# A change to a kernel

A Trainium2 kernel in raw Bass. Each change is traced through the code before it is run; then its result is given, and at the end why.

## The inputs

From the reference program:

~~~python
D_MODEL = 1024
BATCH = 1
SEQ = 1024
DEPTH = 2
CHUNK = 64
HEAD_DIM = 64
N_MIXERS = 2
SWA_Q_HEADS = 16
SWA_KV_HEADS = 4
SWA_WINDOW = 128
SWA_WIN_CHUNKS = SWA_WINDOW // CHUNK
FOX_HEADS = 16
FOX_QBLOCK = 128
D_FF = -(-8 * D_MODEL // (3 * 256)) * 256
ROPE_THETA = 10000.0
RMS_EPS = 1e-6
NEG_INF = -1e30
N_A_LAYERS = (DEPTH + 1) // 2
N_B_LAYERS = DEPTH // 2
kernel_name = "hybrid_swa_sink_fox_trunk"
_drawn_inputs = setup_inputs
def setup_inputs(seed: int = 0) -> dict:
    key = jax.random.key(seed)
    ks = jax.random.split(key, 16)
    f32 = jnp.float32
    D = D_MODEL
    swa_in_w = (SWA_Q_HEADS + 2 * SWA_KV_HEADS) * HEAD_DIM
    fox_in_w = 3 * FOX_HEADS * HEAD_DIM + FOX_HEADS
    x = jax.random.normal(ks[0], (BATCH, SEQ, D), f32)
    norm_mix = 1.0 + 0.05 * jax.random.normal(ks[1], (DEPTH, D), f32)
    norm_ffn = 1.0 + 0.05 * jax.random.normal(ks[2], (DEPTH, D), f32)
    swa_w_in = jax.random.normal(ks[3], (N_A_LAYERS, D, swa_in_w), f32) * D ** -0.5
    swa_sinks = jax.random.normal(ks[4], (N_A_LAYERS, SWA_Q_HEADS), f32)
    swa_w_out = jax.random.normal(ks[5], (N_A_LAYERS, SWA_Q_HEADS * HEAD_DIM, D), f32) * (SWA_Q_HEADS * HEAD_DIM) ** -0.5
    fox_w_in = jax.random.normal(ks[6], (N_B_LAYERS, D, fox_in_w), f32) * D ** -0.5
    fox_f_bias = (jnp.linspace(1.0, 6.0, FOX_HEADS, dtype=f32)[None, :]
                  + 0.1 * jax.random.normal(ks[7], (N_B_LAYERS, FOX_HEADS), f32))
    fox_w_out = jax.random.normal(ks[8], (N_B_LAYERS, FOX_HEADS * HEAD_DIM, D), f32) * (FOX_HEADS * HEAD_DIM) ** -0.5
    ffn_w_gate_up = jax.random.normal(ks[9], (DEPTH, D, 2 * D_FF), f32) * D ** -0.5
    ffn_w_down = jax.random.normal(ks[10], (DEPTH, D_FF, D), f32) * D_FF ** -0.5
    norm_final = 1.0 + 0.05 * jax.random.normal(ks[11], (D,), f32)
    return {"x": x, "norm_mix": norm_mix, "norm_ffn": norm_ffn,
            "swa_w_in": swa_w_in, "swa_sinks": swa_sinks, "swa_w_out": swa_w_out,
            "fox_w_in": fox_w_in, "fox_f_bias": fox_f_bias, "fox_w_out": fox_w_out,
            "ffn_w_gate_up": ffn_w_gate_up, "ffn_w_down": ffn_w_down,
            "norm_final": norm_final}
def setup_inputs(seed=0):
    import zlib
    import numpy as np
    out = dict(_drawn_inputs(seed))
    spreads = {}
    factors = {'swa_sinks': 8.0}
    for name, (base, spread) in spreads.items():
        noise = np.random.default_rng([zlib.crc32(name.encode()), seed]).standard_normal(out[name].shape)
        drawn = base * np.exp(spread * noise) if base else spread * noise
        out[name] = __import__('jax').numpy.asarray(drawn.astype(out[name].dtype))
    for name, factor in factors.items():
        out[name] = (out[name] * factor).astype(out[name].dtype)
    return out
~~~

## The kernel

This version passes the check below. Parts that the changes do not touch are left out, as marked.

~~~python
import numpy as np
from contextlib import ExitStack
import concourse.bass as bass
from concourse import mybir
FP32 = mybir.dt.float32
F32R = mybir.dt.float32r
BF16 = mybir.dt.bfloat16
ALU = mybir.AluOpType
ACT = mybir.ActivationFunctionType
AX = mybir.AxisListType
P = 128
SEQ = 1024
D = 1024
KD = D // P
TT = SEQ // P
HALF = SEQ // 2
HD = 64
CHUNK = 64
# ... lines 19 to 21 left out
D_FF = 2816
FT = D_FF // P
# ... lines 24 to 27 left out
KH = KD // 2
# ... lines 29 to 34 left out
def trunk(nc, x, norm_mix, norm_ffn, swa_w_in, swa_sinks, swa_w_out, fox_w_in, fox_f_bias, fox_w_out,
          w_gate_up, w_down, norm_final, rope, masks, out):
    ctx = ExitStack()
    with ctx:
        base = (nc.sbuf_base + 63) // 64 * 64
        def at(name, kib, shape, dt=FP32):
            return nc.alloc_sbuf_tensor_at(name, shape, dt, offset=base + int(kib * 1024))
# ... lines 42 to 76 left out
        sq_lin = [at(f"sq_lin{i}", 108 + 2 * i, [P, HALF]) for i in range(2)]
        sq_ffn = [at(f"sq_ffn{i}", 92 + 2 * i, [P, HALF]) for i in range(2)]
        cum_all = [at(f"cum_all{i}", (56, 28, 192)[i], [P, SEQ]) for i in range(3)]
        gate_out = [at(f"gate_out{i}", 4 * i, [P, SEQ]) for i in range(2)]
        hid_out = [at(f"hid_out{i}", 8 + 4 * i, [P, SEQ]) for i in range(2)]
        a_raw = [at(f"a_raw{i}", 32 + 8 * i, [P, 2, KD, P]) for i in range(2)]
        a_sum = [at(f"a_sum{i}", 48 + 2 * i, [P, KH, P]) for i in range(4)]
# ... lines 84 to 102 stand in the diff
        SET_AT = (124, 132, 116, 172, 140, 148)
        set_hi = [at(f"set_hi{i}", k, [P, SEQ], F32R) for i, k in enumerate(SET_AT)]
        set_lo = [at(f"set_lo{i}", k + 4, [P, SEQ], F32R) for i, k in enumerate(SET_AT)]
        set_full = [at(f"set_full{i}", k + 4, [P, SEQ]) for i, k in enumerate(SET_AT)]
        d_even = [at(f"d_even{w}", 32 + 4 * w, [P, KD, P]) for w in range(4)]
        d_odd = [[at(f"d_odd{g}{w}", (108, 92)[g] + 4 * w, [P, KD, P]) for w in range(4)] for g in range(DG)]
        d_diff = [at(f"d_diff{i}", 84 + 2 * i, [P, KH, P]) for i in range(2)]
        d_full = [at(f"d_full{i}", B_LO[i], [P, KH, HALF]) for i in range(4)]
        t_out = at("t_out", 16, [P, 4, HALF])
# ... lines 112 to 151 left out
        def sem(name):
            return ctx.enter_context(nc.semaphore(name))
        w_loaded = [sem(f"w_loaded{i}") for i in range(2)]
        w_high = sem("w_high")
        w_split = sem("w_split")
        mm_done = sem("mm_done")
# ... lines 158 to 173 left out
        nat_done = sem("nat_done")
        sd_done = sem("sd_done")
        newton = sem("newton")
        diag_done = sem("diag_done")
        bc_done = sem("bc_done")
        rstd_ready = sem("rstd_ready")
# ... lines 180 to 199 left out
        prod_b = sem("prod_b")
        p1_kept = sem("p1_kept")
        p5_kept = sem("p5_kept")
        p57_kept = sem("p57_kept")
# ... lines 204 to 210 stand in the diff
        n_done = sem("n_done")
        t_dve = sem("t_dve")
        b_high = sem("b_high")
        b_low = sem("b_low")
# ... lines 215 to 230 left out
        x_stored = sem("x_stored")
# ... lines 232 to 242 left out
        def wait(eng, s, value):
            if not (isinstance(value, int) and value <= 0):
                eng.wait_ge(s, value)
        NP = 7
# ... lines 247 to 256 left out
        NORM_SEQ = {(0, None): 0, (1, 0): 1, (1, 1): 2, (2, None): 3, (3, 0): 4, (3, 1): 5, (4, None): 6}
# ... lines 258 to 267 left out
        def prod_at(r, i):
            return (prod_a, 2 * r + i + 1) if i < 2 else (prod_b, 5 * r + i - 1)
        def prod_bank(q, i):
            return bank[4 * q + P_BANK[i]]
# ... lines 272 to 299 left out
        def half(h):
            return slice(h * HALF, (h + 1) * HALF)
# ... lines 302 to 362 left out
        NEWTON_STEPS = 6
# ... lines 364 to 422 left out
        def _(sp):
            def load_w(c, p, src, n=KD, into=w_raw):
                wait(sp, w_split, c - 1)
# ... lines 426 to 430 left out
            def load_out(c0, view, layer):
                sp.wait_ge(mm_done, 2 * (c0 + 1))
# ... lines 433 to 436 left out
            def load_heads(a, u, b):
                wait(sp, a.max_done, 2 * a.steps * (u - 1))
# ... lines 439 to 447 left out
            def load_cum(a, u):
                for e in range(2):
                    wait(sp, a.max_done, a.count(u - 1, e, a.steps - 1) + 1)
                    sp.dma_start(fox_cum(u, e)[:, :], cum_scr[bass.ds(2 * u + e, 1), :].to_broadcast([P, SEQ]))\
                        .then_inc(cum_in[e], 16)
            def load_v(a, u, b):
                wait(sp, a.pv_done, a.groups * (u - 1))
                sp.dma_start(fox_v_of(b)[:, :, :], fox_v[bass.ds(u * P, P), :, :]).then_inc(a.v_in[b], 16)
            def swap_halves(c):
                sp.wait_ge(evac_done, 2 * c + 2)
                wait(sp, c_ready, c)
# ... lines 459 to 473 left out
            def load_a(layer, j, q):
                r = FT * layer + j
                wait(sp, a_low, NP * (r - 1))
                sp.dma_start(a_raw[q][:, 0, :, :], strip(gu_view[layer], j)).then_inc(a_loaded[q], 16)
                sp.dma_start(a_raw[q][:, 1, :, :], strip(gu_view[layer], FT + j)).then_inc(a_loaded[q], 16)
            def store_hid(layer, j, q):
                sp.wait_ge(hid_done, 2 * (FT * layer + j + 1))
                sp.dma_start(hid_scr[:, bass.ds(j, 1), :], hid_out[q][:, :].unsqueeze(1)).then_inc(hid_stored[q], 16)
            def store_t(layer, i):
                sp.wait_ge(t_made, 4 * (KH * DG * layer + i + 1))
# ... lines 484 to 501 left out
            def load_down(layer, c0, stored_x):
# ... lines 503 to 511 left out
                def load_block(n):
# ... lines 513 to 519 left out
                    if (m := d_last_use(n)) is None:
                        sp.wait_ge(*prod_at(last, D_SLOT[n]))
# ... lines 522 to 526 left out
                def load_d(m):
                    load_w(c0 + m, m % 2, view[:, KD * DG:FT, m * P:(m + 1) * P], D_REST, dw_raw)
                def load_x(i):
                    sp.dma_start(x_t[:, 2 * i:2 * i + 2, :], x_scr[:, 2 * i:2 * i + 2, :]).then_inc(x_ffn[i], 16)
                sp.wait_ge(a_low, NP * last)
                for w in range(2):
                    load_even(0, w)
                sp.wait_ge(x_stored, stored_x)
                sp.wait_ge(t_stored, 16 * KH * DG * (layer + 1))
                load_x(2)
                store_hid(layer, FT - 2, 0)
                sp.wait_ge(a_low, NP * (last + 1))
                for w in range(2, 4):
# ... lines 540 to 550 stand in the diff
                load_x(1)
                sp.wait_ge(*prod_at(last, 6))
                for w in range(4):
                    load_odd(1, w)
                for n in range(4, DSTEPS):
# ... lines 556 to 576 left out
            def attention_loads(a):
                if a.fox:
                    sp.wait_ge(gate_stored, 16)
                    sp.wait_ge(stored[0], 16 * FOX_H + 16)
                    sp.wait_ge(x_stored, 16 * (2 * KD + 1))
                    load_pair(a, 0, 0)
                sp.wait_ge(mm_done, 2 * (C_O1 if a.fox else C_O0))
# ... lines 584 to 630 left out
            sp.wait_ge(x_stored, 16)
# ... lines 632 to 638 left out
            sp.wait_ge(w_split, C_A1 + 2)
# ... lines 640 to 656 left out
        def _(pool):
            nc.gpsimd.memset(ones[:, :], 1.0).then_inc(ones_ready, 1)
            def norm_probs(a, u, e, s):
# ... lines 660 to 668 left out
                else:
                    sc = swa_score[sl][:, :].rearrange("p (b w) -> p b w", b=4)
                    nc.gpsimd.tensor_tensor(sc, sc, inv_l[sl][:, :].unsqueeze(2).to_broadcast([P, 4, P]),
                                            ALU.mult).then_inc(a.norm_done, 1)
# ... lines 673 to 685 left out
            def weight_sums(r, q):
                pool.wait_ge(a_loaded[q], 16 * (r - q) + 32)
                a00, a01 = a_block(q, 0), a_block(q, 1)
                a10, a11 = a_raw[q][:, 1, 0:KH, :], a_block(q, 6)
                for n, (dst, in0, in1, op) in enumerate(((0, a10, a11, ALU.add), (1, a00, a10, ALU.subtract),
                                                         (2, a_sum[0][:, :, :], a00, ALU.subtract),
                                                         (3, a01, a_sum[2][:, :, :], ALU.subtract))):
                    wait(pool, a_low, NP * (r - 1) + 3 + n)
# ... lines 694 to 699 stand in the diff
                        weight_sums(FT * layer + 2 * i + q, q)
            def down_sums(layer):
                base, last = DP * layer, FT * layer + FT - 1
                pool.wait_ge(a_low, NP * (last + 1))
                for g in range(DG):
                    for i in (2, 3, 4, 5):
                        for w in range(4):
                            even, odd = d_even[w], d_odd[g][w]
                            before = base + 28 * g + w
                            if i == 2:
# ... lines 710 to 713 left out
                                dst, in0, in1, op = a_sum[w][:, :, :], k_half(odd, 0), k_half(odd, 1), ALU.add
# ... lines 715 to 717 left out
                            elif i == 4:
# ... lines 719 to 722 left out
                                else:
                                    pool.wait_ge(c_done, 4 * (last + 1))
# ... lines 725 to 731 left out
            def sum_squares_out(g):
                used = SQ_USED[g]
                for j in range(2 * KD):
# ... lines 735 to 738 left out
                    wait(pool, sq_used, used)
                    if m == 0:
                        nc.gpsimd.tensor_copy(ssq_ffn[:, half(h)], sq_ffn[j % 2][:, :]).then_inc(sq_used, 1)
# ... lines 742 to 745 left out
            def sum_squares(g):
                def pair(i, first):
                    for p in range(2):
                        for h in range(2):
# ... lines 750 to 752 left out
                            if first and p == 0:
                                nc.gpsimd.tensor_copy(ssq_lin[:, half(h)], sq_lin[h][:, :]).then_inc(sq_used, 1)
# ... lines 755 to 760 left out
            def rope_cosine(c):
                pool.wait_ge(evac_done, 2 * c + 2)
                wait(pool, c_ready, c)
                nc.gpsimd.tensor_tensor(rope_part[:, :], rope_in_part[c % 2][:, :], rope_cos[:, :], ALU.mult).then_inc(cos_done, 1)
            def scale_weights(c):
                pool.wait_ge(w_loaded[c % 2], 8 * (c - c % 2) + 16)
                nc.gpsimd.tensor_tensor(w_raw[c % 2][:, :, :], w_raw[c % 2][:, :, :],
                                        gains[:, 0, :].unsqueeze(2).to_broadcast([P, KD, P]), ALU.mult).then_inc(w_scaled, 1)
# ... lines 769 to 788 left out
        def _(act):
            def high(c, p):
# ... lines 791 to 794 left out
                wait(act, mm_done, 2 * c - 2)
                nc.scalar.activation(w_hi[p][:, :, :], w_raw[p][:, :, :], ACT.Copy).then_inc(w_high, 1)
            def d_high(c, p, n=D_REST):
                act.wait_ge(w_loaded[p], 8 * (c - p) + 16)
                wait(act, mm_done, 2 * c - 2)
                nc.scalar.activation(dw_hi[p][:, 0:n, :], dw_raw[p][:, 0:n, :], ACT.Copy).then_inc(w_high, 1)
            def norm_root(k, part=None):
                if k == 0:
                    act.wait_ge(start_sum, TT)
                else:
                    act.wait_ge(nat_done, NORM_SEQ[k, part])
# ... lines 806 to 808 left out
            def norm_spread(k, part=None):
                rstd = rstd_ffn if k % 2 else rstd_lin
                for h in range(2) if part is None else (part,):
                    act.wait_ge(bc_done, 2 * k + h + 1)
                    nc.scalar.activation(rstd[:, half(h)], bank[6 + h], ACT.Copy).then_inc(rstd_ready, 1)
            def part_high_of(p, before, scale, s, value):
                act.wait_ge(s, value)
                wait(act, stored[p], 16 * (before - p))
                nc.scalar.activation(part_hi[p][:, :], work_c[:, :], ACT.Copy, scale=scale).then_inc(part_high, 1)
            def value_copy(p, n, into, before=None):
                if before is not None:
                    act.wait_ge(stored[p], before)
                for h in range(2):
                    act.wait_ge(part_t, 2 * n + h + 1)
                    nc.scalar.activation(into[p][:, half(h)], bank[4 + h], ACT.Copy).then_inc(value_high, 1)
# ... lines 824 to 848 left out
            def probs_high(a, u, e, s):
# ... lines 850 to 853 left out
                wait(act, a.pv_done, a.groups * u + g - 1)
# ... lines 855 to 861 left out
                else:
                    nc.scalar.activation(swa_p[par][:, :], tb, ACT.Copy).then_inc(a.p_act, 1)
            def result_high(a, u, e, s):
                g = a.group(s)
                act.wait_ge(a.pv_done, a.groups * u + g + 1)
                if a.fox:
                    apart(act)
                    nc.scalar.activation(o_hi[g // 2][:, bass.ds(u, 1), g % 2 * 2 * P:(g % 2 + 1) * 2 * P],
                                         bank[O_BANK][:, 0:2 * P].unsqueeze(1), ACT.Copy).then_inc(a.oh_done, 1)
                else:
                    nc.scalar.activation(swa_out(o_hi, u, s), swa_result(), ACT.Copy).then_inc(a.oh_done, 1)
# ... lines 873 to 896 left out
            def update_out(c0, g, layer):
                k, r0 = g + 1, FT * layer
                for j in range(2 * KD):
# ... lines 900 to 903 left out
                    if j == KD + 1:
                        act.wait_ge(nat_done, NORM_SEQ[k, 0])
                    elif j >= 2:
                        act.wait_ge(sq_used, SQ_USED[g] + j - 1 - (1 if j > KD + 1 else 0))
                    nc.scalar.activation(sq_ffn[j % 2][:, :], x_t[:, m, half(h)], ACT.Square).then_inc(sq_done, 1)
                    if h:
                        act.dma_start(x_scr[:, m, :], x_t[:, m, :]).then_inc(x_stored, 16)
                    if 0 <= j - 2 < NP:
                        weight_high(r0, 0, j - 2)
                    if j == KD + 1:
# ... lines 914 to 924 stand in the diff
                    for p in range(2):
                        c, m = c0 + 2 * i + p, 2 * i + p
                        for h in range(2):
                            act.wait_ge(evac_done, 2 * c + h + 1)
                            apart(act)
                            dst = (h_hi if c_next else x_fin)[:, bass.ds(m, 1), half(h)]
                            nc.scalar.activation(dst, x_t[:, bass.ds(m, 1), half(h)], ACT.Copy,
                                                 scale=gains[:, k + 1, bass.ds(m, 1)]).then_inc(hi_done, 1)
                            squares(m, k, h)
                        if c_next:
                            act.dma_start(x_scr[:, bass.ds(m, 1), :], x_t[:, bass.ds(m, 1), :]).then_inc(x_stored, 16)
# ... lines 936 to 942 left out
            def weight_high(r, q, i):
                if i in S_OF:
                    act.wait_ge(a_summed, 4 * r + i - 1)
                elif i != 1:
                    act.wait_ge(a_loaded[q], 16 * (r - q) + 32)
                wait(act, *prod_at(r - 1, i))
                nc.scalar.activation(a_hi[i][:, :, :], a_block(q, i), ACT.Copy).then_inc(a_high, 1)
            def scaled(dst, k, kh, h):
                for j in range(KH):
                    m = KH * kh + j
                    last = nc.scalar.activation(dst[:, j, :], x_t[:, m, half(h)], ACT.Copy, scale=gains[:, k, m:m + 1])
                return last
            def block_high(layer, k, i):
                if i == 1:
# ... lines 957 to 966 stand in the diff
                    act.wait_ge(t_dve, 4 * layer + {2: 1, 3: 3, 4: 2, 6: 4}[i])
                nc.scalar.activation(b_hi[i][:, :, :], (b_full[i] if i else n00)[:, :, :], ACT.Copy).then_inc(b_high, 1)
            def set_part_high(layer, k):
                act.wait_ge(set_in[k], 16 * (layer + 1))
                nc.scalar.activation(set_hi[k][:, :], set_full[k][:, :], ACT.Copy).then_inc(set_high, 1)
            def down_weight_high(layer, c):
                g, i, w = d_split(c)
                if c >= NP:
                    act.wait_ge(d_prod, DP * layer + c - NP + 1)
                else:
                    act.wait_ge(*prod_at(FT * layer + FT - 1, c))
# ... lines 978 to 983 left out
                nc.scalar.activation(a_hi[c % NP][:, :, :], d_operand(g, i, w), ACT.Copy).then_inc(d_ahigh, 1)
            def down_block_high(layer, n):
                act.wait_ge(d_block_in[n % 4], d_loads(layer, n))
                nc.scalar.activation(b_hi[D_SLOT[n]][:, :, :], d_full[D_SLOT[n]][:, :, :], ACT.Copy).then_inc(d_bhigh, 1)
            def down_act(layer, c0):
                for c in range(DP):
                    if c % 4 == 2 and c // 4 + 2 < DSTEPS:
                        down_block_high(layer, c // 4 + 2)
                    if c + NP < DP:
                        down_weight_high(layer, c + NP)
                    if c in D_SET_TICK:
                        set_part_high(layer, D_SET_TICK.index(c))
                    if c in D_W_TICK:
                        act.wait_ge(d_prod, DP * layer + 4 * 13)
                        d_high(c0 + D_W_TICK.index(c), D_W_TICK.index(c))
            def keep_first(r, q):
# ... lines 1000 to 1005 stand in the diff
                    keep_first(r, q)
                if not last and not first:
                    weight_high(r + 1, 1 - q, 0)
# ... lines 1009 to 1017 stand in the diff
                elif last:
                    down_weight_high(layer, 0)
                    down_block_high(layer, 0)
                    down_weight_high(layer, 1)
# ... lines 1022 to 1027 stand in the diff
                    weight_high(r + 1, 1 - q, 5)
                else:
                    down_block_high(layer, 1)
                    down_weight_high(layer, 3)
                    down_weight_high(layer, 4)
                act.wait_ge(c_done, 4 * r + 3)
                nc.scalar.activation(gate_out[q][:, half(1)], gate_out[q][:, half(1)], ACT.Silu).then_inc(silu_done, 1)
                if not last:
                    weight_high(r + 1, 1 - q, 6)
                else:
                    down_weight_high(layer, 5)
# ... lines 1039 to 1061 stand in the diff
                        products_act(r0 + 2 * i + q, q)
                products_act(r0 + FT - 2, 0)
                products_act(r0 + FT - 1, 1, False, True, layer, c0)
                down_act(layer, c0)
            act.dma_start(gains[:, 0:1, :], norm_mix[0:1].rearrange("a (k p) -> p a k", p=P), allow_slow_non_contiguous=True).then_inc(gain_in, 16)
            for t in range(TT):
                ps, here = start_ps(t), (slice(None), slice(None), slice(t * P, (t + 1) * P))
                act.wait_ge(xin_t, t + 1)
                nc.scalar.activation(h_hi[here], ps, ACT.Copy)
                nc.scalar.activation(x_t[here], ps, ACT.Copy).then_inc(start_copy, 1)
# ... lines 1072 to 1075 left out
            act.dma_start(x_scr[:, :, :], x_t[:, :, :]).then_inc(x_stored, 16)
# ... lines 1077 to 1086 left out
            act.wait_ge(x_stored, 16)
# ... lines 1088 to 1094 left out
            nc.scalar.activation(wf_hi, wf_raw[:, :, :], ACT.Copy).then_inc(gate_w, 1)
# ... lines 1096 to 1128 left out
            act.wait_ge(x_stored, 16 * (2 * KD + 1))
# ... lines 1130 to 1134 left out
            act.wait_ge(newton, NEWTON_STEPS * 7)
# ... lines 1136 to 1142 left out
        def _(dve):
            V = nc.vector
            def low(c, p):
                dve.wait_ge(w_high, c + 1)
                V.tensor_tensor(w_lo[p][:, :, :], w_raw[p][:, :, :], w_hi[p][:, :, :].bitcast(FP32), ALU.subtract)\
                    .then_inc(w_split, 1)
            def d_low(c, p, n=D_REST):
                dve.wait_ge(w_high, c + 1)
                V.tensor_tensor(dw_lo[p][:, 0:n, :], dw_raw[p][:, 0:n, :], dw_hi[p][:, 0:n, :].bitcast(FP32), ALU.subtract)\
                    .then_inc(w_split, 1)
            newton_at = [0]
            def step(ins):
                newton_at[0] += 1
                ins.then_inc(newton, 1)
                dve.wait_ge(newton, newton_at[0])
# ... lines 1158 to 1168 left out
            def norm_diag(k, part=None):
# ... lines 1170 to 1172 left out
                V.tensor_tensor(diag[:, c, :], ident[:, :].unsqueeze(1).to_broadcast([P, n, P]),
                                nat_y[:, c].unsqueeze(2).to_broadcast([P, n, P]), ALU.mult).then_inc(diag_done, 1)
            def scale_half(c, h, dst, src):
                dve.wait_ge(mm_done, 2 * c + h + 1)
                V.tensor_tensor(dst[:, half(h)], src, rstd_lin[:, half(h)], ALU.mult).then_inc(evac_done, 1)
# ... lines 1178 to 1214 left out
            def inverse(a, u, e, s):
# ... lines 1216 to 1221 left out
                else:
                    V.tensor_reduce(psum_l[sl][:, 1:4], swa_score[sl][:, P:4 * P].rearrange("p (b w) -> p b w", b=3),
                                    AX.X, ALU.add).then_inc(a.rows_done, 1)
# ... lines 1225 to 1229 left out
            def probs_copy(a, u, e, s):
                g = a.group(s)
                if a.fox and s:
                    wait(dve, a.pv_done, a.groups * u + g - 1)
# ... lines 1234 to 1237 left out
                if not a.fox and s % 2:
                    wait(dve, a.pv_done, a.groups * u + g - 1)
# ... lines 1240 to 1278 left out
            def add_strip(c, m, p):
                for h in range(2):
                    dve.wait_ge(mm_done, 2 * c + h + 1)
                    xs = x_t[:, bass.ds(m, 1), half(h)]
                    V.tensor_tensor(xs, bank[2 * p + h].unsqueeze(1), xs, ALU.add).then_inc(evac_done, 1)
            def update_out(c0, layer, back, k):
                for j in range(2 * KD):
# ... lines 1286 to 1290 left out
                    dve.wait_ge(mm_done, 2 * (c0 + j) + 2)
                    V.tensor_tensor(x_t[:, m, half(h)], bank[j % 4], x_t[:, m, half(h)], ALU.add).then_inc(evac_done, 2)
                    if j < 2 * KD - 2:
                        low(c0 + j + 2, j % 2)
                    if 0 <= j - 2 < NP:
# ... lines 1296 to 1314 stand in the diff
                        dve.wait_ge(hi_done, 2 * k + h + 1)
                        V.scalar_tensor_tensor(out=h_lo[:, k, half(h)], in0=x_t[:, k, half(h)],
                                               scalar=gains[:, 2, k:k + 1], in1=h_hi[:, k, half(h)].bitcast(FP32),
                                               op0=ALU.mult, op1=ALU.subtract).then_inc(h_ready, 1)
# ... lines 1319 to 1326 left out
            def weight_low(r, q, i):
                dve.wait_ge(a_high, NP * r + i + 1)
                V.tensor_tensor(a_lo[i][:, :, :], a_block(q, i), a_hi[i][:, :, :].bitcast(FP32), ALU.subtract)\
                    .then_inc(a_low, 1)
            def minus_part(dst, k, kh, h, other, j):
                m = KH * kh + j
                return V.scalar_tensor_tensor(out=dst[:, j, :], in0=x_t[:, m, half(h)], scalar=gains[:, k, m:m + 1],
                                              in1=other[:, j, :], op0=ALU.mult, op1=ALU.subtract)
            def first_minus(dst, k, kh, other, js):
                for j in js:
                    last = minus_part(dst, k, kh, 1, other, j)
                last.then_inc(t_dve, 1)
            def block_low(layer, k, i):
                dve.wait_ge(b_high, NP * layer + i + 1)
                high_part = b_hi[i][:, :, :].bitcast(FP32)
                if i in (1, 5):
# ... lines 1343 to 1368 stand in the diff
                dve.wait_ge(set_high, D_REST * layer + k + 1)
                V.tensor_tensor(set_lo[k][:, :], set_full[k][:, :], set_hi[k][:, :].bitcast(FP32), ALU.subtract)\
                    .then_inc(set_low, 1)
            def hidden_mixed(layer, r, i):
                n, (even, odd) = 4 * (KH * DG * layer + i), hid_out
                dve.wait_ge(hid_done, 2 * (r + 1))
                wait(dve, t_stored, 16 * (KH * DG * layer + i))
                V.tensor_tensor(t_out[:, 0, :], even[:, half(1)], even[:, half(0)], ALU.subtract).then_inc(t_made, 1)
                V.tensor_tensor(t_out[:, 1, :], odd[:, half(1)], even[:, half(1)], ALU.subtract).then_inc(t_made, 1)
                dve.wait_ge(t_made, n + 1)
                V.tensor_tensor(t_out[:, 2, :], odd[:, half(1)], t_out[:, 0, :], ALU.subtract).then_inc(t_made, 1)
                dve.wait_ge(t_made, n + 3)
                V.tensor_tensor(t_out[:, 3, :], odd[:, half(0)], t_out[:, 2, :], ALU.subtract).then_inc(t_made, 1)
                dve.wait_ge(t_made, n + 4)
            def down_weight_low(layer, c):
                g, i, w = d_split(c)
                dve.wait_ge(d_ahigh, DP * layer + c + 1)
                V.tensor_tensor(a_lo[c % NP][:, :, :], d_operand(g, i, w), a_hi[c % NP][:, :, :].bitcast(FP32), ALU.subtract)\
# ... lines 1387 to 1392 left out
            def down_dve(layer, c0):
                base = DP * layer
                for c in range(DP):
# ... lines 1396 to 1401 left out
                    wait(dve, d_add, base + c - 3)
                    V.tensor_tensor(x_t[:, m, half(h)], d_bank(c), x_t[:, m, half(h)], ALU.add).then_inc(d_add, 1)
                    if c % 4 == 2 and c // 4 + 2 < DSTEPS:
                        down_block_low(layer, c // 4 + 2)
                    if c + NP < DP:
                        down_weight_low(layer, c + NP)
                    if c in D_SET_TICK:
# ... lines 1409 to 1421 stand in the diff
                dve.wait_ge(p1_kept, r + 1)
                wait(dve, hid_done, 2 * (r - 1))
                V.tensor_tensor(gate_h[0], bk(1), p1_keep[:, :], ALU.add).then_inc(c_raw, 1)
                if not last and not first:
                    weight_low(r + 1, 1 - q, 1)
# ... lines 1427 to 1436 stand in the diff
                    down_weight_low(layer, 0)
                    down_block_low(layer, 0)
                    down_weight_low(layer, 1)
                    down_weight_low(layer, 2)
                dve.wait_ge(u2_kept, r + 1)
                dve.wait_ge(p57_kept, r + 1)
                wait(dve, hid_stored[q], 8 * (r - q))
                V.tensor_tensor(hid_h[1], u2_keep[:, :], p57_keep[:, :], ALU.add).then_inc(c_raw, 1)
                if not last:
                    weight_low(r + 1, 1 - q, 4)
# ... lines 1447 to 1450 left out
                dve.wait_ge(*prod_at(r, 5))
                V.tensor_tensor(gate_h[1], bk(5), u2_keep[:, :], ALU.add).then_inc(c_raw, 1)
# ... lines 1453 to 1458 left out
                dve.wait_ge(c_done, 4 * r + 3)
                V.tensor_tensor(hid_h[1], hid_h[1], gate_h[1], ALU.mult).then_inc(hid_done, 1)
                if last:
                    down_weight_low(layer, 5)
                dve.wait_ge(*prod_at(r, 6))
                V.tensor_tensor(hid_h[0], bk(6), u2_keep[:, :], ALU.add).then_inc(c_raw, 1)
                if not last:
                    weight_low(r + 1, 1 - q, 6)
                by_norm(hid_h[0], 0, 4)
                dve.wait_ge(c_done, 4 * r + 4)
                V.tensor_tensor(hid_h[0], hid_h[0], gate_h[0], ALU.mult).then_inc(hid_done, 1)
                if last:
                    down_weight_low(layer, 6)
# ... lines 1472 to 1479 stand in the diff
                with dve.Fori(1, KH * DG) as i:
                    for q in range(2):
                        products_dve(r0 + 2 * i + q, 2 * i + q, q)
                    hidden_mixed(layer, r0 + 2 * i + 1, i)
                with dve.Fori(KH * DG, FT // 2 - 1) as i:
                    for q in range(2):
                        products_dve(r0 + 2 * i + q, 2 * i + q, q)
                products_dve(r0 + FT - 2, FT - 2, 0)
                products_dve(r0 + FT - 1, FT - 1, 1, False, True, layer, c0)
                down_dve(layer, c0)
            V.memset(eps_c[:, :], EPS)
            for t in range(TT):
# ... lines 1492 to 1494 left out
                wait(dve, start_sum, t)
                V.tensor_tensor_reduce(out=work_c[:, :], in0=start_x[t][:, :], in1=start_x[t][:, :], scale=1.0, scalar=0.0,
                                       op0=ALU.mult, op1=ALU.add, accum_out=start_ssq[:, t:t + 1]).then_inc(start_sum, 1)
# ... lines 1498 to 1501 left out
            dve.wait_ge(rstd_ready, 2)
            def rope_finish(c):
# ... lines 1504 to 1506 left out
                V.tensor_tensor(work_b[:, :], work_b[:, :], rope_sin[:, :], ALU.mult).then_inc(sin_done, 1)
                dve.wait_ge(sin_done, c + 1)
                dve.wait_ge(cos_done, c + 1)
                if c == 0:
                    dve.wait_ge(x_stored, 16)
                if c < SWA_Q // 2:
                    V.scalar_tensor_tensor(out=swa_q[:, c, :], in0=work_b[:, :], scalar=-1.0, in1=rope_part[:, :],
                                           op0=ALU.mult, op1=ALU.subtract).then_inc(c_ready, 1)
# ... lines 1515 to 1517 left out
            for c in range(SWA_IN - SWA_V):
# ... lines 1519 to 1523 left out
                if c == 2:
# ... lines 1525 to 1528 left out
                    V.tensor_scalar(sinks[:, :], sinks[:, :], -1.0, None, ALU.mult).then_inc(const_ready, 1)
            for p in range(SWA_V):
                c = SWA_IN - SWA_V + p
                wait(dve, value_high, 2 * p)
# ... lines 1533 to 1545 left out
            dve.wait_ge(rstd_ready, 6)
# ... lines 1547 to 1549 left out
            def fox_in_strip(m, p, scale=-1.0):
                wait(dve, part_low, m)
# ... lines 1552 to 1608 left out
        def _(pe):
# ... lines 1610 to 1641 left out
            def norm_bc(k, part=None):
                pe.wait_ge(diag_done, NORM_SEQ[k, part] + 1)
                diag = diag_ffn if k % 2 else diag_lin
                for h in range(2) if part is None else (part,):
                    T.matmul(bank[6 + h], ones[:, :], diag[:, 4 * h:4 * h + 4, :], start=True, stop=True)\
                        .then_inc(bc_done, 1)
# ... lines 1648 to 1664 left out
            def value_chunks(c0, pairs, freed, early=()):
                def pair(i, first):
                    for p in range(2):
                        c = c0 + 2 * i + p
                        n = 2 * i + p
                        def after(h):
# ... lines 1671 to 1691 left out
            def qk(a, u, e, s, b=0):
# ... lines 1693 to 1714 left out
                else:
                    for b in range(4):
                        c = 2 * s + b // 2
                        first = (c - 1) * CHUNK if c % 2 else c * CHUNK
# ... lines 1719 to 1729 left out
            def transposes(a, u, e, s):
# ... lines 1731 to 1733 left out
                for j, blocks in enumerate(a.blocks[s]):
# ... lines 1735 to 1737 left out
                    else:
                        wait(pe, *swa_copied(n - ago))
# ... lines 1740 to 1747 left out
            def pv(a, u, e, s, b=0):
# ... lines 1749 to 1756 left out
                wait(pe, a.o_free, a.groups * u + g)
# ... lines 1758 to 1782 left out
            def out_early(a, i):
                if i < 2 * a.steps - 2:
                    return
                if i == 2 * a.steps - 2:
                    pe.wait_ge(w_split, (C_O1 if a.fox else C_O0) + 1)
# ... lines 1788 to 1804 left out
            def attention(a):
                pe.wait_ge(const_ready, 4)
                pe.wait_ge(evac_done, 2 * (C_O1 if a.fox else C_O0))
                pe.wait_ge(rstd_ready, 6 if a.fox else 2)
# ... lines 1809 to 1817 left out
            def out_projection(a, c0, k, layer):
                pe.wait_ge(w_split, c0 + 2)
                out_first(a, 1, range(early_tiles(a)), True)
                pe.wait_ge(a.o_free, a.total)
                for m in range(2):
                    out_first(a, m, range(early_tiles(a), KD), False).then_inc(mm_done, 2)
                for j in range(2, 2 * KD):
                    h, p = j // KD, j % 2
                    pe.wait_ge(w_split, c0 + j + 1)
# ... lines 1827 to 1832 left out
                    last.then_inc(mm_done, 2)
# ... lines 1834 to 1837 left out
            def product(r, q, i, blocks=None):
                pe.wait_ge(a_low, NP * r + i + 1)
                if blocks is not None:
                    pe.wait_ge(b_low, blocks + i + 1)
                if i == 4:
                    pe.wait_ge(p1_kept, r + 1)
                if i == 5:
                    pe.wait_ge(p5_kept, r + 1)
                if i == 6:
                    pe.wait_ge(p57_kept, r + 1)
                out_ps, more = prod_bank(q, i), i >= 4
                for j in range(KH):
                    T.matmul(out_ps, a_hi[i][:, j, :], b_hi[i][:, j, :], start=not more and j == 0, stop=False,
                             skip_group_check=True)
                    T.matmul(out_ps, a_hi[i][:, j, :], b_lo[i][:, j, :], start=False, stop=False,
                             skip_group_check=True)
                    last = T.matmul(out_ps, a_lo[i][:, j, :], b_hi[i][:, j, :], start=False, stop=j == KH - 1,
                                    skip_group_check=True)
                last.then_inc(prod_at(r, i)[0], 1)
            def products(r, q):
                wait(pe, c_done, 4 * (r - 1))
                for i in range(NP):
                    product(r, q, i)
            def ffn(layer, c0, k):
                r0, b0 = FT * layer, NP * layer
                pe.wait_ge(evac_done, 2 * (c0 - 1))
                product(r0, 0, 0, b0)
                norm_sums(k, 1)
                product(r0, 0, 1, b0)
                for i in range(2):
# ... lines 1868 to 1877 stand in the diff
                        products(r0 + 2 * i + q, q)
                down_products(layer)
                def set_wait(h, k):
                    pe.wait_ge(set_low, D_REST * layer + k + 1)
# ... lines 1882 to 1885 left out
            def down_products(layer):
                base, last = DP * layer, FT * layer + FT - 1
                for c in range(DP):
# ... lines 1889 to 1897 left out
                    elif w == 0:
                        pe.wait_ge(c_done, 4 * (last + i))
# ... lines 1900 to 1983 left out
~~~

## The check

Each version is built for the chip and then run in the instruction-level simulator with its race detector on. The run must end, and the outputs must be finite and agree with the reference within bounds. A version can fail by a data race, a semaphore race, a deadlock, NaN or inf, wrong values, a read of memory that it has not written, or a refusal by the build. The simulator fills memory that was never written with NaN and refuses most reads of bytes that still belong to an earlier tile.

## Change 1, to the kernel above

~~~diff
--- before.py
+++ after.py
@@ -84,19 +84,17 @@
         a_hi = [at(f"a_hi{i}", 56 + 4 * i, [P, KH, P], F32R) for i in range(7)]
         a_lo = [at(f"a_lo{i}", 58 + 4 * i, [P, KH, P], F32R) for i in range(7)]
         p1_keep = at("p1_keep", 84, [P, HALF])
-        p5_keep = at("p5_keep", 86, [P, HALF])
-        p57_keep = at("p57_keep", 88, [P, HALF])
-        u2_keep = at("u2_keep", 90, [P, HALF])
+        p5_keep = at("p5_keep", 24, [P, HALF])
+        p57_keep = at("p57_keep", 28, [P, HALF])
+        u2_keep = at("u2_keep", 26, [P, HALF])
         diag_ffn = at("diag_ffn", 84, [P, TT, P])
         rstd_ffn = at("rstd_ffn", 88, [P, SEQ])
-        B_AT = (188, 172, 156, 140, 108, 132, 92)
-        B_LO = (196, 180, 164, 148, 116, 124, 100)
+        B_AT = (188, 172, 156, 140, 124, 108, 92)
+        B_LO = (196, 180, 164, 148, 132, 116, 100)
         b_hi = [at(f"b_hi{i}", B_AT[i], [P, KH, HALF], F32R) for i in range(7)]
         b_lo = [at(f"b_lo{i}", B_LO[i], [P, KH, HALF], F32R) for i in range(7)]
-        b_full = [None, None] + [at(f"b_full{i}", 100 if i == 2 else B_LO[i], [P, KH, HALF]) for i in range(2, 7)]
+        b_full = [None, None] + [at(f"b_full{i}", 96 if i == 2 else B_LO[i], [P, KH, HALF]) for i in range(2, 7)]
         n00 = at("n00", 124, [P, KH, HALF])
-        b_full[4] = at("b_full4", 132, [P, KH, HALF])
-        rstd_gu = at("rstd_gu", 24, [P, SEQ])
         dw_raw = [at(f"dw_raw{i}", 180 + 4 * i, [P, KD, P]) for i in range(2)]
         dw_hi = [at(f"dw_hi{i}", 188 + 4 * i, [P, KD, P], F32R) for i in range(2)]
         dw_lo = [at(f"dw_lo{i}", 196 + 4 * i, [P, KD, P], F32R) for i in range(2)]
@@ -204,7 +202,6 @@
         u2_kept = sem("u2_kept")
         c_done = sem("c_done")
         c_raw = sem("c_raw")
-        rstd_moved = sem("rstd_moved")
         silu_done = sem("silu_done")
         hid_done = sem("hid_done")
         hid_stored = [sem(f"hid_stored{i}") for i in range(2)]
@@ -540,11 +537,12 @@
                     load_even(0, w)
                 for n in range(4):
                     load_block(n)
-                sp.wait_ge(*prod_at(last, 4))
+                sp.wait_ge(*prod_at(last, 5))
                 for w in range(4):
                     load_odd(0, w)
                 store_hid(layer, FT - 1, 1)
                 load_x(0)
+                sp.wait_ge(c_done, 4 * (last + 1))
                 load_x(3)
                 for q in range(2):
                     sp.wait_ge(hid_stored[q], 16 * (FT // 2 * (layer + 1)))
@@ -694,6 +692,7 @@
                     wait(pool, a_summed, 4 * r + n)
                     nc.gpsimd.tensor_tensor(a_sum[dst][:, :, :], in0, in1, op).then_inc(a_summed, 1)
             def ffn_sums(layer):
+                pool.wait_ge(b_low, NP * layer + 4)
                 weight_sums(FT * layer + 1, 1)
                 with pool.Fori(1, FT // 2) as i:
                     for q in range(2):
@@ -914,11 +913,11 @@
                         norm_root(k, 0)
                     if j == KD + 2:
                         norm_spread(k, 0)
+                    if j == KD + 2:
+                        scaled(n00, k, 0, 0).then_inc(n_done, 1)
                     if j == KD + 3:
-                        scaled(n00, k, 0, 0).then_inc(n_done, 1)
+                        block_high(layer, k, 0)
                     if j == KD + 4:
-                        block_high(layer, k, 0)
-                    if j == KD + 5:
                         block_high(layer, k, 1)
             def update_ffn(c0, k, c_next=None):
                 def pair(i, ahead):
@@ -957,10 +956,10 @@
                     scaled(b_hi[1], k, 1, 0).then_inc(b_high, 1)
                     return
                 if i == 5:
-                    act.wait_ge(t_dve, 4 * layer + 4)
-                    act.wait_ge(b_low, NP * layer + 5)
                     scaled(b_hi[5], k, 1, 1).then_inc(b_high, 1)
                     return
+                if i == 4:
+                    act.wait_ge(b_low, NP * layer + 2)
                 if i == 0:
                     act.wait_ge(n_done, layer + 1)
                 else:
@@ -1000,6 +999,13 @@
                 act.wait_ge(*prod_at(r, 0))
                 wait(act, c_done, 4 * r - 3)
                 nc.scalar.activation(p1_keep[:, :], prod_bank(q, 0), ACT.Copy).then_inc(p1_kept, 1)
+            def keep_third(r, q, after=None):
+                if after is not None:
+                    act.wait_ge(t_dve, after)
+                    act.wait_ge(x_stored, 16 * (2 * KD * (r // FT) + KD + 1))
+                act.wait_ge(*prod_at(r, 2))
+                wait(act, p57_kept, r)
+                nc.scalar.activation(p5_keep[:, :], prod_bank(q, 2), ACT.Copy).then_inc(p5_kept, 1)
             def products_act(r, q, first=False, last=False, layer=0, c0=0):
                 bk = lambda i: prod_bank(q, i)
                 if not first:
@@ -1009,9 +1015,8 @@
                     weight_high(r + 1, 1 - q, 1)
                 act.wait_ge(c_done, 4 * r + 1)
                 nc.scalar.activation(gate_out[q][:, half(0)], gate_out[q][:, half(0)], ACT.Silu).then_inc(silu_done, 1)
-                act.wait_ge(*prod_at(r, 2))
-                wait(act, p57_kept, r)
-                nc.scalar.activation(p5_keep[:, :], bk(2), ACT.Copy).then_inc(p5_kept, 1)
+                if not first:
+                    keep_third(r, q)
                 if not last and not first:
                     weight_high(r + 1, 1 - q, 2)
                     weight_high(r + 1, 1 - q, 3)
@@ -1022,6 +1027,8 @@
                     down_weight_high(layer, 2)
                 act.wait_ge(*prod_at(r, 4))
                 wait(act, c_done, 4 * r)
+                if first:
+                    act.wait_ge(b_low, NP * layer + 6)
                 nc.scalar.activation(u2_keep[:, :], bk(4), ACT.Copy).then_inc(u2_kept, 1)
                 if not last:
                     weight_high(r + 1, 1 - q, 4)
@@ -1039,23 +1046,23 @@
                     down_weight_high(layer, 6)
             def ffn(layer, c0, k):
                 r0 = FT * layer
-                for i in (2, 3, 4):
-                    block_high(layer, k, i)
-                weight_high(r0 + 1, 1, 0)
+                block_high(layer, k, 2)
+                for i in range(2):
+                    weight_high(r0 + 1, 1, i)
+                block_high(layer, k, 3)
+                act.wait_ge(nat_done, NORM_SEQ[k, 1])
+                act.wait_ge(mm_done, 2 * c0)
+                block_high(layer, k, 5)
+                keep_first(r0, 0)
+                block_high(layer, k, 4)
                 norm_root(k, 1)
-                weight_high(r0 + 1, 1, 1)
-                keep_first(r0, 0)
                 nc.scalar.activation(warm[:, :], eps_c[:, :], ACT.Silu)
-                for i in (5, 6):
-                    block_high(layer, k, i)
+                keep_third(r0, 0, 4 * layer + 4)
+                block_high(layer, k, 6)
                 for i in (2, 3):
                     weight_high(r0 + 1, 1, i)
                 norm_spread(k, 1)
-                act.wait_ge(b_low, NP * layer + 6)
-                act.wait_ge(x_stored, 16 * (2 * KD * layer + KD + 1))
-                act.wait_ge(rstd_ready, 2 * k + 2)
-                nc.scalar.activation(rstd_gu[:, :], rstd_ffn[:, :], ACT.Copy).then_inc(rstd_moved, 1)
-                products_act(r0, 0, True)
+                products_act(r0, 0, True, False, layer)
                 products_act(r0 + 1, 1)
                 with act.Fori(1, FT // 2 - 1) as i:
                     for q in range(2):
@@ -1296,19 +1303,21 @@
                         weight_low(FT * layer, 0, j - 2)
                     if j == KD + 1:
                         norm_diag(k, 0)
+                    if j == KD + 4:
+                        block_low(layer, k, 0)
                     if j == KD + 5:
-                        block_low(layer, k, 0)
-                    if j == KD + 6:
                         block_low(layer, k, 1)
                     if j == 2 * KD - 2:
                         dve.wait_ge(evac_done, 2 * (c0 + j) + 2)
+                        dve.wait_ge(w_split, c0 + 2 * KD)
                         first_minus(b_full[2], k, 0, n00, range(KH))
                         dve.wait_ge(t_dve, 4 * layer + 1)
-                        for i in range(KH - 1):
+                        for i in range(2):
                             minus_part(b_full[4], k, 1, 1, b_full[2], i)
                     if j == 2 * KD - 1:
                         dve.wait_ge(evac_done, 2 * (c0 + j) + 2)
-                        minus_part(b_full[4], k, 1, 1, b_full[2], KH - 1).then_inc(t_dve, 1)
+                        minus_part(b_full[4], k, 1, 1, b_full[2], 2)
+                        minus_part(b_full[4], k, 1, 1, b_full[2], 3).then_inc(t_dve, 1)
             def update_ffn(c0, c_next=None):
                 def low_part(k):
                     for h in range(2):
@@ -1343,26 +1352,26 @@
                     for j in range(KH):
                         last = minus_part(b_lo[i], k, 1, 0 if i == 1 else 1, high_part, j)
                 else:
-                    if i == 4:
-                        dve.wait_ge(nat_done, NORM_SEQ[k, 1])
                     last = V.tensor_tensor(b_lo[i][:, :, :], (b_full[i] if i else n00)[:, :, :], high_part, ALU.subtract)
                 last.then_inc(b_low, 1)
             def blocks_dve(layer, k):
                 dve.wait_ge(n_done, layer + 1)
                 dve.wait_ge(t_dve, 4 * layer + 2)
                 V.tensor_tensor(b_full[3][:, :, :], b_full[4][:, :, :], n00[:, :, :], ALU.subtract).then_inc(t_dve, 1)
+                for i in range(2):
+                    weight_low(FT * layer + 1, 1, i)
                 block_low(layer, k, 2)
                 block_low(layer, k, 3)
-                for i in range(2):
-                    weight_low(FT * layer + 1, 1, i)
-                block_low(layer, k, 4)
                 dve.wait_ge(b_low, NP * layer + 3)
                 for j in range(KH):
                     last = minus_part(b_full[6], k, 1, 0, b_full[4], j)
                 last.then_inc(t_dve, 1)
+                dve.wait_ge(t_dve, 4 * layer + 4)
+                block_low(layer, k, 4)
+                block_low(layer, k, 5)
+                keep_sum(FT * layer, 0)
+                block_low(layer, k, 6)
                 norm_diag(k, 1)
-                block_low(layer, k, 5)
-                block_low(layer, k, 6)
                 for i in (2, 3):
                     weight_low(FT * layer + 1, 1, i)
             def set_part_low(layer, k):
@@ -1409,13 +1418,18 @@
                         set_part_low(layer, D_SET_TICK.index(c))
                     if c in D_W_TICK:
                         d_low(c0 + D_W_TICK.index(c), D_W_TICK.index(c))
+            def keep_sum(r, q):
+                dve.wait_ge(*prod_at(r, 3))
+                dve.wait_ge(p5_kept, r + 1)
+                wait(dve, c_done, 4 * r - 2)
+                V.tensor_tensor(p57_keep[:, :], prod_bank(q, 3), p5_keep[:, :], ALU.add).then_inc(p57_kept, 1)
             def products_dve(r, j, q, first=False, last=False, layer=0, c0=0):
                 bk = lambda i: prod_bank(q, i)
                 gate_h = [gate_out[q][:, half(h)] for h in range(2)]
                 hid_h = [hid_out[q][:, half(h)] for h in range(2)]
                 def by_norm(x, h, n):
                     dve.wait_ge(c_raw, 4 * r + n)
-                    V.tensor_tensor(x, x, rstd_gu[:, half(h)], ALU.mult).then_inc(c_done, 1)
+                    V.tensor_tensor(x, x, rstd_ffn[:, half(h)], ALU.mult).then_inc(c_done, 1)
                 if not last and not first:
                     weight_low(r + 1, 1 - q, 0)
                 dve.wait_ge(*prod_at(r, 1))
@@ -1427,10 +1441,8 @@
                 by_norm(gate_h[0], 0, 1)
                 if not last and not first:
                     weight_low(r + 1, 1 - q, 2)
-                dve.wait_ge(*prod_at(r, 3))
-                dve.wait_ge(p5_kept, r + 1)
-                wait(dve, c_done, 4 * r - 2)
-                V.tensor_tensor(p57_keep[:, :], bk(3), p5_keep[:, :], ALU.add).then_inc(p57_kept, 1)
+                if not first:
+                    keep_sum(r, q)
                 if not last and not first:
                     weight_low(r + 1, 1 - q, 3)
                 elif last:
@@ -1472,8 +1484,8 @@
             def ffn(layer, c0, k, stored_x):
                 r0 = FT * layer
                 blocks_dve(layer, k)
+                dve.wait_ge(rstd_ready, 2 * k + 2)
                 dve.wait_ge(x_stored, stored_x)
-                dve.wait_ge(rstd_moved, layer + 1)
                 products_dve(r0, 0, 0, True)
                 products_dve(r0 + 1, 1, 1)
                 hidden_mixed(layer, r0 + 1, 0)
@@ -1868,10 +1880,11 @@
                     product(r0 + 1, 1, i)
                 for i in range(2, NP):
                     product(r0, 0, i, b0)
-                    if i == 3:
-                        norm_bc(k, 1)
+                pe.wait_ge(newton, NEWTON_STEPS * NORM_SEQ[k, 1] + 1)
+                product(r0 + 1, 1, 2)
+                norm_bc(k, 1)
                 pe.wait_ge(rstd_ready, 2 * k + 2)
-                for i in range(2, NP):
+                for i in range(3, NP):
                     product(r0 + 1, 1, i)
                 with pe.Fori(1, FT // 2) as i:
                     for q in range(2):
~~~

### Trace

1. Inventory, in diff order.
 - Layout: `p5_keep` moves to 24, `p57_keep` to 28, `u2_keep` to 26. Blocks 4 and 5 swap places (`b_hi[4]` 124, `b_lo[4]` 132, `b_hi[5]` 108, `b_lo[5]` 116). `b_full[2]` moves to 96. `rstd_gu` goes.
 - Semaphore `rstd_moved` goes.
 - SP: odd-strip loads wait for product 5; `load_x(3)` waits for `c_done`.
 - Pool: `ffn_sums` waits for `b_low` 7·layer+4.
 - ACT `update_out`: `n00`, block 0 and block 1 come one tick earlier.
 - ACT `block_high`: block 5 loses two waits; block 4 gains `b_low` +2.
 - ACT: `keep_third` is split out, `u2_keep` gains a first-time wait, and `ffn` is reordered to blocks 2, 3, 5, 4, 6.
 - DVE: low ticks move, a `w_split` wait is added, `blocks_dve` is reordered, `keep_sum` is split out, and `by_norm` reads `rstd_ffn`.
 - PE: `product(r0 + 1, 1, 2)` moves before `norm_bc(k, 1)`, behind a `newton` wait.

2. Keep buffers. `load_x(2)` is paired with `t_out` at 16 to 24, and `load_x(3)` now waits for the last `c_done`. This suggests x_t covers 0 to 32 with strip m at 4m; its declaration is left out. Then `p5_keep` is x_t[6] half 0, `u2_keep` x_t[6] half 1, and `p57_keep` x_t[7] half 0.
 Could `keep_third` overwrite x_t[6] half 0 too early? Its last readers are block 1 (high on ACT, low on DVE), `b_full[6]`, and the store DMA. ACT waits for `b_low` +2 in block 4, then `t_dve` +4, then `x_stored` 16·(16·layer+9). The start store, eight strips of this update and sixteen per earlier layer give exactly that count. Closed.
 `u2_keep`: the last reader is block 5 low, closed by `act.wait_ge(b_low, NP * layer + 6)`. `p57_keep`: DVE waits for `p5_kept`, which ACT raises only after the store wait. Closed.

3. `rstd_ffn` at 88 to 92 now has no keep buffer on top of it. `p1_keep` at 84 to 86 overlaps half 0 of `diag_ffn`, which `norm_bc(k, 0)` has already read before `norm_spread(k, 0)` on ACT. Half 1 is 86 to 88 and is written later by `norm_diag(k, 1)`, disjoint from `p1_keep`. `d_diff` at 84 to 88 does not reach 88. Closed.

4. `b_full[2]` covers 96 to 104 and overlaps `b_hi[6]` (92 to 100) and `b_full[6]` (100 to 108). DVE waits for `b_low` +3 before writing `b_full[6]`, so both the high and the low of block 2 have read it. ACT writes `b_hi[6]` after `t_dve` +4. Closed. Whether 96 to 104 touches the out-projection weights depends on declarations left out.

5. `b_hi[4]` at 124 to 132 is now on top of `n00`. The last `n00` reader is `b_full[3] = b_full[4] - n00`, which raises `t_dve` to +3. ACT's `block_high(layer, k, 3)` waits for `t_dve` +3 and precedes block 4. Block 0 low is covered by `b_low` +2. Closed.

6. Block 4 is in place: `b_full[4]` and `b_lo[4]` both occupy 132 to 140. `block_low(4)` must therefore follow both the write of `b_hi[4]` and ACT's read of `b_full[4]`. Which wait says so? The printed wait is `dve.wait_ge(b_high, NP * layer + i + 1)`, value +5 for i=4.
 ACT's increments of `b_high` in layer 0:
 - block 0 in `update_out`: 1
 - block 1: 2
 - block 2 in `ffn`: 3
 - block 3: 4
 - block 5, `scaled(b_hi[5], k, 1, 1).then_inc(b_high, 1)`: 5
 - block 4: 6
 - block 6: 7
 Formerly block 4 was fifth. Now the fifth increment says that `b_hi[5]` is written and says nothing about `b_hi[4]`.

7. Does another wait cover block 4? Between the two highs ACT runs `keep_first(r0, 0)`, which waits for product 0 and copies, then `block_high(4)` with its waits on `b_low` +2 and `t_dve` +2. DVE before `block_low(4)` runs: `n_done`; `t_dve` +2; `b_full[3]`; weight lows 0 and 1 of r0+1 (`a_high`); block lows 2 and 3 (`b_high` +3, +4); `b_low` +3; `b_full[6]`; then `t_dve` +4, DVE's own count. The weight highs for r0+1 are issued by ACT before block 3. Nothing there is raised by or after ACT's block 4. The first DVE wait that needs it is `block_low(5)`, value +6, one instruction too late.

8. Concrete schedule, layer 0. ACT finishes block 5, `b_high` = 5. ACT copies `p1_keep`, then starts `ACT.Copy` from `b_full[4]` into `b_hi[4]`. DVE passes `wait_ge(b_high, 5)` as soon as its `b_full[6]` is complete. It then executes `b_lo[4] = b_full[4] - b_hi[4]`. This reads 124 to 132 while ACT is yet to write or is writing it, and writes 132 to 140 while ACT reads it. The Trainium skill describes the engines as independent, ordered by semaphores only, so two unordered pairs exist in SBUF.
 Could timing hide it? The ordering is missing on every schedule. The two streams also meet closely: after `b_high` = 4, ACT still has four scales, a PSUM copy and a 2048-element copy, against DVE's block 3 low and four 512-element operations.

9. Block 5 low waits for +6, by which time `b_hi[5]` is written: safe. Block 6 waits for 7: safe. `product(r0, 0, 4)` waits for `b_low` +5, but that count now follows a bad subtraction.

10. Is there a deadlock first? `keep_first` needs product 0, whose `b_low` +1 comes from `update_out`. `keep_third` needs product 2, with `b_low` +3 ahead of it on DVE. `keep_sum` needs product 3, with `b_low` +4. `product(r0, 5)` needs `p5_kept`, and product 6 needs `p57_kept` and `b_low` +7, which DVE issues after `keep_sum`. `product(r0 + 1, 1, 2)` needs weight 2, made after `norm_diag(k, 1)`, which does not need it. Of the weights of r0+1, the Pool wait `b_low` +4 needs only 0 and 1, which use no sums. No cycle is found.

11. Is it a semaphore race instead? All `b_high` increments come from ACT in queue order, so the count itself is well defined; only its meaning shifted. The first failure is the unordered memory access on `b_hi[4]` and `b_full[4]`, expected in layer 0 before any output exists. Forecast: a data race between ACT's `block_high(4)` and DVE's `block_low(4)`.

Verdict before the run: it fails with a data race (chance of passing: 4 in 100).

### Result

The version failed with a data race.

~~~text
RaceCondition: Single-core race (core 0)
READ(b_hi4_181) without proper synchronization with prior op WRITE(b_hi4_181) which is Activation instruction #314, but this READ is only synchronized with Activation instructions through #312.
Prior Instruction I-2482 : ACT Activation wait:S[t_dve]>=2 out=[dt.float32r@b_hi4_181_set:[[2048, 128], [1, 2048]]] in=[dt.float32@b_full4_193_set:[[2048, 128], [1, 2048]], 0, 1, 0] func=ActivationFunctionType.Copy  update:S[b_high]++1
Current Instruction I-5510 : DVE TensorTensor wait:S[b_high]>=5 out=[dt.float32r@b_lo4_188_set:[[2048, 128], [1, 2048]]] in=[dt.float32@b_full4_193_set:[[2048, 128], [1, 2048]], dt.float32@b_hi4_181_set:[[2048, 128], [1, 2048]]] op=AluOpType.subtract  update:S[b_low]++1
~~~

## Trying a fix

Steps 6 to 8 found this fault. The message's DVE read of `b_hi4` waits `S[b_high]>=5`, the count raised by block 5's high; ACT instruction #314, I-2482, raises the sixth. `block_low(4)` must wait for layer base plus 6, leaving the new ACT order intact.

~~~diff
--- before.py
+++ after.py
@@ -1347,5 +1347,5 @@
                 last.then_inc(t_dve, 1)
             def block_low(layer, k, i):
-                dve.wait_ge(b_high, NP * layer + i + 1)
+                dve.wait_ge(b_high, NP * layer + (6 if i == 4 else i + 1))
                 high_part = b_hi[i][:, :, :].bitcast(FP32)
                 if i in (1, 5):
~~~

The sixth `b_high` increment follows ACT's write of `b_hi[4]` and its read of `b_full[4]`, so both hazards of the in-place subtraction close. ACT reaches it with product 0, `b_low` +2 and `t_dve` +2, none of which needs block 4's low, so no cycle arises. Blocks 5 and 6 keep sufficient waits. The remaining risk is a second fault hidden behind the first, mainly in left-out layout or in `norm_bc` against the early product. Chance of passing: 80 in 100.

The patched version passed the check.

The run confirms that the changed wait value removes the reported race and that no second fault stops this version; it was not run on a chip. The patch cures the fault and keeps the whole reorder, giving up only the unsafe overlap of the two block-4 steps. The list of what ACT needs, given with the patch, is not complete: ACT also passes, among others, `t_dve` +3 in `block_high(layer, k, 3)`, and the waits on `nat_done` and `mm_done` ahead of block 5. The first comes from DVE's `b_full[3]`, before any low of block 4; `mm_done` is raised in `out_projection`; the code that raises `nat_done` is left out, and the run that ended is what shows no cycle through them. The printed lines show no other place to mend.

## Why change 1 failed

A wait at `i + 1` covers block i only while block i's increment is among the first `i + 1` of its layer. Block 5, now fifth, is still covered by its wait at +6; block 4, now sixth, is not covered by +5. Before the change ACT raised `b_high` for blocks 0 to 6 in index order, so `i + 1` in `block_low` always named the right high; that order protected the read of `b_hi[4]`. The in-place write came with the change: before it, `b_lo[4]` stood at 116 and `b_full[4]` at 132, and now both stand at 132, so the same wait must also cover ACT's read of `b_full[4]`.

A chip is exposed too: engines synchronize only through semaphores, by the Trainium skill's architecture page, so `b_lo[4]` could come from stale or half-written bytes (not run). The rule comes from the code's counts and the message.

The trace in hindsight. Step 6 decided it by counting ACT's increments in their new order, and step 7 by excluding any other DVE wait; both hold. Step 2 inferred the `x_t` layout from a left-out declaration, and step 4 left the overlap with the out-projection weights open. The pass of the patched version shows no simulator fault at either place, and it bears out step 10's finding of no cycle.

To carry over. When a producer's blocks are reordered under one counting semaphore, list its increments in the new order and recheck every wait whose value is computed from the block index, even where that wait line is unchanged.
